# A change to a kernel

A Trainium2 kernel in raw Bass. Each change is traced through the code before it is run; then its result is given, and at the end why.

## The inputs

From the reference program:

~~~python
D_MODEL = 1024
BATCH = 1
SEQ = 2048
DEPTH = 1
DEC_BATCH = 8
DEC_SEQ = 8
PAST_LEN = 4096
PAGE_SIZE = 128
HD = 64
N_ATT_HEADS = D_MODEL // 128
ATT_WIDTH = N_ATT_HEADS * HD
MLSTM_HEADS = 4
MLSTM_WIDTH = D_MODEL - ATT_WIDTH
MLSTM_HD = MLSTM_WIDTH // MLSTM_HEADS
ROT_DIM = HD // 4
ROPE_THETA = 500000.0
DILATED = ((128, 1), (512, 4), (2048, 16))
MAX_WINDOW = 2048
BLOCK = 128
CONV_W = 4
CHUNK = 128
D_FF = 4 * D_MODEL
EPS = 1e-6
IN_SIZES = (ATT_WIDTH, ATT_WIDTH, ATT_WIDTH, 2 * MLSTM_WIDTH, MLSTM_WIDTH, MLSTM_WIDTH, 2 * MLSTM_HEADS)
IN_COLS = sum(IN_SIZES)
IN_SPLITS = tuple(int(s) for s in np.cumsum(IN_SIZES)[:-1])
kernel_name = 'dilated_swa_mlstm_hybrid_step'
_drawn_inputs = setup_inputs
def setup_inputs(seed: int = 0) -> dict:
    key = jax.random.key(seed)
    ks = jax.random.split(key, 20)
    nrm = jax.random.normal
    wb = min(MAX_WINDOW, PAST_LEN)
    f_bias = jnp.linspace(3.0, 6.0, MLSTM_HEADS, dtype=jnp.float32)[None, :] + 0.1 * nrm(ks[9], (DEPTH, MLSTM_HEADS))
    i_bias = 0.1 * nrm(ks[10], (DEPTH, MLSTM_HEADS))
    return {
        'x_prompt': nrm(ks[0], (BATCH, SEQ, D_MODEL), jnp.float32),
        'x_sample': nrm(ks[1], (DEC_BATCH, DEC_SEQ, D_MODEL), jnp.float32),
        'cache_win_k': nrm(ks[2], (DEPTH, DEC_BATCH, wb, N_ATT_HEADS, HD), jnp.float32),
        'cache_win_v': nrm(ks[3], (DEPTH, DEC_BATCH, wb, N_ATT_HEADS, HD), jnp.float32),
        'state_conv': nrm(ks[4], (DEPTH, DEC_BATCH, CONV_W - 1, 2 * MLSTM_WIDTH), jnp.float32),
        'state_C': 0.2 * nrm(ks[5], (DEPTH, DEC_BATCH, MLSTM_HEADS, MLSTM_HD, MLSTM_HD), jnp.float32),
        'state_n': 0.2 * nrm(ks[6], (DEPTH, DEC_BATCH, MLSTM_HEADS, MLSTM_HD), jnp.float32),
        'state_m': jax.random.uniform(ks[7], (DEPTH, DEC_BATCH, MLSTM_HEADS), jnp.float32, 0.0, 4.0),
        'norm1_g': 1.0 + 0.01 * nrm(ks[8], (DEPTH, D_MODEL)),
        'w_in': nrm(ks[11], (DEPTH, D_MODEL, IN_COLS)) * D_MODEL ** -0.5,
        'b_gate': jnp.concatenate([i_bias, f_bias], axis=-1),
        'w_conv': nrm(ks[12], (DEPTH, CONV_W, 2 * MLSTM_WIDTH)) * CONV_W ** -0.5,
        'b_conv': 0.01 * nrm(ks[13], (DEPTH, 2 * MLSTM_WIDTH)),
        'mh_norm_g': 1.0 + 0.01 * nrm(ks[14], (DEPTH, MLSTM_WIDTH)),
        'w_out': nrm(ks[15], (DEPTH, D_MODEL, D_MODEL)) * D_MODEL ** -0.5,
        'norm2_g': 1.0 + 0.01 * nrm(ks[16], (DEPTH, D_MODEL)),
        'w_up': nrm(ks[17], (DEPTH, D_MODEL, D_FF)) * D_MODEL ** -0.5,
        'w_down': nrm(ks[18], (DEPTH, D_FF, D_MODEL)) * D_FF ** -0.5,
        'norm_f_g': 1.0 + 0.01 * nrm(ks[19], (D_MODEL,)),
    }
def setup_inputs(seed=0):
    import zlib
    import numpy as np
    out = dict(_drawn_inputs(seed))
    spreads = {}
    factors = {'norm1_g': 2.942,
     'mh_norm_g': 45.689,
     'norm2_g': 32.355,
     'norm_f_g': 32.677,
     'b_conv': 8.0}
    for name, (base, spread) in spreads.items():
        noise = np.random.default_rng([zlib.crc32(name.encode()), seed]).standard_normal(out[name].shape)
        drawn = base * np.exp(spread * noise) if base else spread * noise
        out[name] = __import__('jax').numpy.asarray(drawn.astype(out[name].dtype))
    for name, factor in factors.items():
        out[name] = (out[name] * factor).astype(out[name].dtype)
    return out
~~~

## The kernel

This version passes the check below. Parts that the changes do not touch are left out, as marked.

~~~python
import numpy as np
import concourse.bass as bass
from concourse import mybir
from contextlib import ExitStack
F32 = mybir.dt.float32
F32R = mybir.dt.float32r
BF16 = mybir.dt.bfloat16
ALU = mybir.AluOpType
ACT = mybir.ActivationFunctionType
AX = mybir.AxisListType
P = 128
D = 1024
KC = D // P
SEQ = 2048
DEC_B, DEC_T = 8, 8
NS = DEC_B * DEC_T
NT = SEQ + NS
TILES = SEQ // P + 1
ROWS = TILES * P
H, HD = 8, 64
# ... lines 21 to 24 left out
DFF = 4 * D
WB = 2048
EPS = 1e-6
NEG = -1.0e30
NCH = SEQ // P
QK, KK, VK, OB, VB = range(5)
# ... lines 31 to 33 left out
REC_AT = SHARED_AT + 2184
# ... lines 35 to 39 left out
        self.eng, self.sem, self.n, self.moved = eng, sem, 0, 0
# ... lines 41 to 45 left out
    def link(self, ins):
        self.mark(ins)
        self.wait()
# ... lines 49 to 52 left out
        self.chain, self.trips, self.per = chain, trips, per
# ... lines 54 to 57 left out
        self.chain.moved = i * self.per
# ... lines 59 to 62 left out
        self.chain.n = self.start + self.trips * self.per
        self.chain.moved = 0
        return self.fori.__exit__(*e)
class Norm:
    def __init__(self, nc, sem, tag, rows_of, xb, xn, small, gain, hi, lo, tr, ident):
        self.nc, self.rows_of, self.xb, self.xn, self.small, self.gain = nc, rows_of, xb, xn, small, gain
        self.hi, self.lo, self.tr, self.ident = hi, lo, tr, ident
        self.x_in = [sem(f"{tag}_x_in{s}") for s in range(2)]
        self.ssq, self.var, self.root, self.xn_ready, self.turned, self.hi_ready, self.lo_ready = (
            sem(f"{tag}_{n}") for n in ("ssq", "var", "root", "xn", "turned", "hi", "lo"))
    def load(self, sp, T, s, first):
        if not first:
            sp.wait_ge(self.xn_ready, T - 1)
        sp.dma_start(self.xb[:, s], self.rows_of(T)).then_inc(self.x_in[s], 16)
    def act_stats(self, act, T, s, half, first):
        act.wait_ge(self.x_in[s], 16 * half + 16)
        if not first:
            act.wait_ge(self.turned, T - 1)
        q = self.small
        self.nc.scalar.activation(self.xn[:, s], self.xb[:, s], ACT.Square,
                                  accum_out=q[:, s, 0:1]).then_inc(self.ssq, 1)
        act.wait_ge(self.var, T + 1)
        self.nc.scalar.activation(q[:, s, 2:3], q[:, s, 1:2], ACT.Ln).then_inc(self.root, 1)
        act.wait_ge(self.root, 2 * T + 1)
        self.nc.scalar.activation(q[:, s, 3:4], q[:, s, 2:3], ACT.Exp, scale=-0.5).then_inc(self.root, 1)
    def dve_scale(self, dve, chain, T, s):
        v, q = self.nc.vector, self.small
        dve.wait_ge(self.ssq, T + 1)
        v.tensor_scalar(q[:, s, 1:2], q[:, s, 0:1], 1.0 / D, EPS, ALU.mult, ALU.add).then_inc(self.var, 1)
        dve.wait_ge(self.root, 2 * T + 2)
        chain.link(v.tensor_tensor(q[:, s, 4:5], q[:, s, 3:4], q[:, s, 3:4], ALU.mult))
        chain.link(v.tensor_tensor(q[:, s, 5:6], q[:, s, 4:5], q[:, s, 1:2], ALU.mult))
        chain.link(v.tensor_scalar(q[:, s, 6:7], q[:, s, 5:6], -0.5, 1.5, ALU.mult, ALU.add))
        chain.link(v.tensor_tensor(q[:, s, 7:8], q[:, s, 6:7], q[:, s, 3:4], ALU.mult))
        v.scalar_tensor_tensor(self.xn[:, s], self.xb[:, s], q[:, s, 7:8], self.gain[:],
                               ALU.mult, ALU.mult).then_inc(self.xn_ready, 1)
    def pe_turn(self, pe, T, s, first):
        pe.wait_ge(self.xn_ready, T + 1)
        if not first:
            pe.wait_ge(self.lo_ready, T - 1)
        for k in range(KC):
            last = self.nc.tensor.transpose(self.tr[2 * s + k // 4][:, (k % 4) * P:(k % 4 + 1) * P],
                                            self.xn[:, s, k * P:(k + 1) * P], self.ident[:])
        last.then_inc(self.turned, 1)
    def act_hi(self, act, T, s, col):
        act.wait_ge(self.turned, T + 1)
        for half in range(2):
            last = self.nc.scalar.activation(self.hi[:, 4 * half:4 * half + 4, bass.ds(col, P)],
                                             self.tr[2 * s + half][:].rearrange("p (k c) -> p k c", k=4), ACT.Copy)
        last.then_inc(self.hi_ready, 1)
    def dve_lo(self, dve, T, s, col):
        dve.wait_ge(self.hi_ready, T + 1)
        for half in range(2):
            last = self.nc.vector.tensor_tensor(
                self.lo[:, 4 * half:4 * half + 4, bass.ds(col, P)],
                self.tr[2 * s + half][:].rearrange("p (k c) -> p k c", k=4),
                self.hi[:, 4 * half:4 * half + 4, bass.ds(col, P)].bitcast(F32), ALU.subtract)
        last.then_inc(self.lo_ready, 1)
    def sync_group(self, sp, n, between=None):
# ... lines 122 to 156 left out
    def pe_group(self, pe, n, after=None):
# ... lines 158 to 168 left out
        ins = nc.tensor.matmul(out, al, bh, start=False, stop=(k == n - 1))
# ... lines 170 to 172 left out
def project(K):
    nc, sem = K.nc, K.sem
    GT0, GN = (0, 8), (8, 9)
    SPLIT = 8 * P
    W = KC * 512
    RAW_AT = 3 * W + 2 * D
    ACC_AT = RAW_AT + 2 * (4 + SPLIT)
    with ExitStack() as ctx:
        def sb(name, shape, dt=F32):
            return ctx.enter_context(nc.sbuf_tensor("p1_" + name, shape, dt))
        hT_hi = sb("hT_hi", [P, KC, 9 * P], F32R)
        hT_lo = sb("hT_lo", [P, KC, 9 * P], F32R)
        def front(name, at, shape, dt=F32):
# ... lines 186 to 191 left out
        xb = front("xb", 3 * W, [P, 2, D])
        staged = K.place("p1_staged", 0, [P, 2 * NCH, AW])
        wq_raw = xb[:, 1]
        xn = sb("xn", [P, 2, D])
        small = sb("small", [P, 2, 8])
# ... lines 197 to 207 left out
        acc = front("acc", ACC_AT, [P, 2, SPLIT + NS])
# ... lines 209 to 215 left out
        bank = [ctx.enter_context(nc.psum_tensor(f"p1_bank{i}", [P, 512], F32)) for i in range(8)]
        ident = K.ident
        wq_in, wt_in, hi_half, lo_half = sem("p1_wq_in"), sem("p1_wt_in"), sem("p1_hi_half"), sem("p1_lo_half")
        gain_in = sem("p1_gain_in")
        const_in, hi_ready, lo_ready = sem("p1_const_in"), sem("p1_w_hi"), sem("p1_w_lo")
# ... lines 221 to 229 left out
        xv = K.x.rearrange("(t p) d -> t p d", p=P)
        norm = Norm(nc, sem, "p1", lambda T: xv[T], xb, xn, small, gain, hT_hi, hT_lo,
# ... lines 232 to 245 left out
        def _(sp):
# ... lines 247 to 252 left out
            def load_tile(x):
                n, src = x // 2, K.win[KK] if x % 2 else K.proj[QK]
                rows = src[P * n:P * (n + 1)]
                if x % 2:
                    rows = rows.rearrange("(e u) c -> u e c", u=16)
                sp.dma_start(staged[:, x], rows).then_inc(staged_in, 16)
            for g in range(2):
# ... lines 260 to 264 left out
                base = 13 * g
# ... lines 266 to 304 left out
        def _(pool):
# ... lines 306 to 308 left out
            def lo(E, dst, hi, src):
# ... lines 310 to 317 left out
            for g in range(2):
                base = 13 * g
# ... lines 320 to 336 left out
        def _(act):
# ... lines 338 to 378 left out
            def keep(g, b, t, slot):
# ... lines 380 to 384 left out
                dst = K.win[b] if b in (KK, VK) and T < SEQ // P else K.proj[b]
                act.dma_start(dst[T * P:(T + 1) * P, :], stage[:, slot]).then_inc(stage_out[slot], 16)
            def store_gates(g):
                for q, w in enumerate(GW[g]):
                    act.wait_ge(gate_ready, 2 * g + q + 1)
                    for kind in range(2):
                        src = stage[MH * kind:MH * (kind + 1), q, 0:w]
                        if w == 512:
                            dst = K.gate_rows[kind].rearrange("(c h) p -> h c p", h=MH)[:, 8 * g + 4 * q:8 * g + 4 * q + 4]
                            src = src.rearrange("h (c p) -> h c p", p=P)
                        else:
                            dst = K.gate_sample[kind].rearrange("(b h) t -> h b t", h=MH)
# ... lines 397 to 659 left out
        self.K, self.bank = K, bank
# ... lines 661 to 684 left out
        K, s, t = self.K, self.s, self.t
# ... lines 686 to 691 left out
        K, nc, s, t = self.K, self.K.nc, self.s, self.t
# ... lines 693 to 700 left out
        K, nc, s = self.K, self.K.nc, self.s
# ... lines 702 to 709 left out
        K, nc, s, t = self.K, self.K.nc, self.s, self.t
# ... lines 711 to 720 left out
        K, nc, s, t = self.K, self.K.nc, self.s, self.t
# ... lines 722 to 736 left out
        A, s, t = self.K.nc.scalar.activation, self.s, self.t
# ... lines 738 to 744 left out
        A, s, t, own = self.K.nc.scalar.activation, self.s, self.t, self.own
# ... lines 746 to 750 left out
        own.mark(A(self.WTI, self.MP, ACT.Exp, bias=self.NGT))
# ... lines 752 to 754 left out
        chain = self.chain = Chain(dve, s["own"])
# ... lines 756 to 762 left out
        s, chain = self.s, self.chain
# ... lines 764 to 768 left out
        s, t, chain = self.s, self.t, self.chain
# ... lines 770 to 779 left out
        K, s, RP = self.K, self.s, self.RP
# ... lines 781 to 800 left out
        self.at = {}
# ... lines 802 to 848 left out
def mix_prompt(K):
    nc, sem = K.nc, K.sem
# ... lines 851 to 853 left out
    T = Slots()
    with ExitStack() as ctx:
        def sb(name, shape, dt=F32):
            return ctx.enter_context(nc.sbuf_tensor("mx_" + name, shape, dt))
# ... lines 858 to 988 left out
        def _(pool):
            g_ = nc.gpsimd
# ... lines 991 to 1054 left out
        def _(act):
            A = nc.scalar.activation
            nc.scalar.preload_act_table_set(LN_EXP)
            for n in range(NCH):
                act.wait_ge(s["staged_turned"], 2 * n + 1)
                A(qT[:, :, P * n:P * (n + 1)], opening[2 * n % 8].rearrange("p (c t) -> p c t", t=P), ACT.Copy,
                  scale=HD ** -0.5).then_inc(s["q_out"], 1)
# ... lines 1062 to 1079 left out
            for g in range(T.count + 5):
                for m in T.pieces(g, "x"):
                    act.wait_ge(s["hh"], m)
                    for e in range(2):
                        act.wait_ge(s["made"], T.made(("x", m, e)))
                        for k in range(2):
                            h = 2 * e + k
                            ins = A(num[:, h], rot[T.bank(("x", m, e))][:, VW * k:VW * (k + 1)], ACT.Copy,
                                    scale=K.tab_p[:, 1, MH * m + h:MH * m + h + 1])
# ... lines 1089 to 1191 left out
                v.tensor_tensor(sm[:, 8], sm[:, 7], sm[:, 4], ALU.mult).then_inc(s["scale"], 1)
# ... lines 1193 to 1209 left out
        def _(pe):
# ... lines 1211 to 1238 left out
            def turn(g):
# ... lines 1240 to 1246 left out
            def values(g):
# ... lines 1248 to 1251 left out
                for i, group in enumerate(T.values(g)):
                    out = open_group(group)
                    for x in range(4):
                        h = 4 * (y if blocks == 2 else i) + x
                        for b in range(blocks):
                            for r in (0, 64):
                                at = P * (blocks * (4 * i + x) + b) + r
# ... lines 1259 to 1299 left out
class OutHead:
    def __init__(self, K):
        place, sem = K.place, K.sem
        self.K = K
        self.w_hi = place("out_w_hi", 0, [P, KC, D], F32R)
        at = REC_AT
# ... lines 1306 to 1311 left out
        at = 8192
# ... lines 1313 to 1318 left out
        self.xn = place("out_xn", at + 9216, [P, D])
        self.small = place("out_small", at + 10240, [P, 8])
# ... lines 1321 to 1329 left out
    def load(self, sp, t):
        K, p, rows = self.K, t % 2, slice(t * P, (t + 1) * P)
        sp.dma_start(self.pt[p][:], K.parts[:, rows, :].rearrange("a p (h c) -> p a h c", h=H)).then_inc(self.tile_in[p], 16)
        sp.dma_start(self.mb[p][:], K.mix[rows, AW:D]).then_inc(self.tile_in[p], 16)
# ... lines 1334 to 1371 left out
        place, sem = K.place, K.sem
        self.hT_hi = place("mlp_hT_hi", TOP, [P, KC, 6 * P], F32R)
        self.hT_lo = place("mlp_hT_lo", TOP + 6144, [P, KC, 6 * P], F32R)
        self.gain2 = place("mlp_gain2", TOP + 12288, [P, D])
# ... lines 1376 to 1378 left out
        self.wu_in, self.wu_hi_ready, self.wu_lo_ready = sem("mlp_wu_in"), sem("mlp_wu_hi"), sem("mlp_wu_lo")
# ... lines 1380 to 1384 left out
def sample_tables():
# ... lines 1386 to 1404 left out
    rows = P // DEC_T
# ... lines 1406 to 1411 left out
class Turns:
# ... lines 1413 to 1428 left out
    def turned(self, kind, b, i):
# ... lines 1430 to 1445 left out
def mix_sample(K):
    nc, sem = K.nc, K.sem
# ... lines 1448 to 1451 left out
    T = Turns()
    with ExitStack() as ctx:
        def sb(name, shape, dt=F32):
            return ctx.enter_context(nc.sbuf_tensor("sm_" + name, shape, dt))
        O = K.out
# ... lines 1457 to 1494 left out
        bank = [ctx.enter_context(nc.psum_tensor(f"sm_bank{i}", [P, 512], F32)) for i in range(8)]
# ... lines 1496 to 1589 left out
        def rows(x):
# ... lines 1591 to 1773 left out
        def _(pe):
            mm, tp = nc.tensor.matmul, nc.tensor.transpose
            ident = K.ident
# ... lines 1777 to 1780 left out
            def keys(b, ci):
                p = b % 2
                for x in range(4 * ci, 4 * ci + 4):
                    dst = open_group("k", b, x)
# ... lines 1785 to 1808 left out
            def second_half(b):
                p = b % 2
                pe.wait_ge(s["exps"], b + 1)
                for i in range(4):
                    dst = open_group("p", b, i)
# ... lines 1814 to 1887 left out
def project_out(K):
    nc, sem = K.nc, K.sem
    NP = SEQ // P
    HEAD = 6
    with ExitStack() as ctx:
        O, M = K.out, K.to_mlp
        xt, xn, small, xg = O.xt, O.xn, O.small, O.xg
        bank = [ctx.enter_context(nc.psum_tensor(f"out_bank{i}", [P, 512], F32)) for i in range(8)]
        x_in = [sem(f"out_x_in{q}") for q in range(3)]
        rows_in = sem("out_rows_in")
        x2_out = M.x2_out
        turned, hi_ready, lo_ready, prod_mm, added = (sem("out_" + n) for n in ("turned", "hi", "lo", "prod_mm", "added"))
        gain_in, ssq, var, root, newton, gained, scaled, n_turned, n_hi, n_lo = (
            sem("out_n_" + n) for n in ("gain_in", "ssq", "var", "root", "newton", "gained", "scaled", "turned", "hi", "lo"))
        block = ctx.enter_context(nc.Block(no_gpsimd_drain=True))
        xv = K.x.rearrange("(t p) d -> t p d", p=P)
# ... lines 1904 to 1906 left out
        def _(sp):
            def load_x(t):
                sp.dma_start(xt[t % 3][:], xv[t]).then_inc(x_in[t % 3], 16)
# ... lines 1910 to 1930 left out
        def _(pool):
# ... lines 1932 to 1939 left out
            g.tensor_tensor(M.wu_lo0[:], M.wu_raw[:], M.wu_hi0[:].bitcast(F32), ALU.subtract).then_inc(M.wu_lo_ready, 1)
        @block.scalar
        def _(act):
            A = nc.scalar.activation
            nc.scalar.preload_act_table_set(LN_EXP)
            def hi(t):
                p, w = t % 2, width(t)
                act.wait_ge(turned, t + 1)
# ... lines 1948 to 1956 left out
            def norm_hi(n):
                p = (n + 1) % 2
                act.wait_ge(n_turned, n + 1)
                for e in range(2):
                    ins = A(M.hT_hi[:, 4 * e:4 * e + 4, P * n:P * (n + 1)],
                            bank[2 * p + e][:].rearrange("p (k c) -> p k c", k=4), ACT.Copy)
                ins.then_inc(n_hi, 1)
            hi(0)
            O.exp(act, 1)
            for t in range(NP + 2):
                if 0 <= t - 1 < HEAD:
                    n = t - 1
                    act.wait_ge(added, 2 * n + 2)
                    if n:
                        act.wait_ge(n_turned, n)
                    A(xn[:], xt[n % 3][:], ACT.Square, accum_out=small[:, 0:1]).then_inc(ssq, 1)
# ... lines 1973 to 1976 left out
                if 0 <= t - 1 < HEAD:
                    n = t - 1
                    act.wait_ge(var, n + 1)
                    A(small[:, 2:3], small[:, 1:2], ACT.Ln).then_inc(root, 1)
                    act.wait_ge(root, 2 * n + 1)
                    A(small[:, 3:4], small[:, 2:3], ACT.Exp, scale=-0.5).then_inc(root, 1)
# ... lines 1983 to 1986 left out
                if 0 <= t - 1 < HEAD:
                    n = t - 1
                    act.wait_ge(newton, n + 1)
                    act.wait_ge(gained, n + 1)
                    A(xn[:], xg[:], ACT.Copy, scale=small[:, 7:8]).then_inc(scaled, 1)
                if t == HEAD + 5:
                    act.wait_ge(M.wu_in, 16)
                    A(M.wu_hi0[:], M.wu_raw[:], ACT.Copy).then_inc(M.wu_hi_ready, 1)
        @block.vector
        def _(dve):
# ... lines 1997 to 1999 left out
            def lo(t):
# ... lines 2001 to 2006 left out
                ins.then_inc(lo_ready, 1)
            def add(t):
                rows, x = width(t), xt[t % 3]
                dve.wait_ge(x_in[t % 3], 16 * (t // 3) + 16)
                for e in range(2):
                    dve.wait_ge(prod_mm, 2 * t + e + 1)
                    v.tensor_tensor(x[0:rows, 512 * e:512 * e + 512], x[0:rows, 512 * e:512 * e + 512],
                                    bank[4 + 2 * (t % 2) + e][0:rows, :], ALU.add).then_inc(added, 1)
            def norm_lo(n):
                p = (n + 1) % 2
                dve.wait_ge(n_hi, n + 1)
                for e in range(2):
                    ins = v.tensor_tensor(M.hT_lo[:, 4 * e:4 * e + 4, P * n:P * (n + 1)],
                                          bank[2 * p + e][:].rearrange("p (k c) -> p k c", k=4),
                                          M.hT_hi[:, 4 * e:4 * e + 4, P * n:P * (n + 1)].bitcast(F32), ALU.subtract)
                ins.then_inc(n_lo, 1)
            def inverse_root(n):
                q = small
                dve.wait_ge(root, 2 * n + 2)
# ... lines 2026 to 2028 left out
                if n:
                    dve.wait_ge(scaled, n)
                v.tensor_tensor(q[:, 7:8], q[:, 6:7], q[:, 3:4], ALU.mult).then_inc(newton, 1)
# ... lines 2032 to 2035 left out
            for t in range(NP + 2):
                if 0 <= t - 1:
                    add(t - 1)
                if t + 2 < NP:
                    O.shift(dve, chain, t + 2)
                if 0 <= t - 1 < HEAD:
                    dve.wait_ge(ssq, t)
                    v.tensor_scalar(small[:, 1:2], small[:, 0:1], 1.0 / D, EPS, ALU.mult, ALU.add).then_inc(var, 1)
                if 0 <= t - 2 < HEAD:
                    norm_lo(t - 2)
# ... lines 2046 to 2049 left out
                if t + 1 <= NP:
                    lo(t + 1)
        @block.tensor
        def _(pe):
            def turn(t):
# ... lines 2055 to 2059 left out
                if t >= 2:
                    pe.wait_ge(lo_ready, t - 1)
                if 0 <= t - 3 < HEAD:
                    pe.wait_ge(n_lo, t - 2)
                for k in range(KC):
                    m = (O.ma if k < 4 else O.mb)[p]
                    ins = nc.tensor.transpose(bank[2 * p + k // 4][:, (k % 4) * P:(k % 4) * P + w],
                                              m[0:w, (k % 4) * P:(k % 4 + 1) * P], K.ident[0:w, 0:w])
                ins.then_inc(turned, 1)
            def norm_turn(n):
                p = (n + 1) % 2
                pe.wait_ge(scaled, n + 1)
                pe.wait_ge(lo_ready, n + 2)
                for k in range(KC):
                    ins = nc.tensor.transpose(bank[2 * p + k // 4][:, (k % 4) * P:(k % 4 + 1) * P],
                                              xn[:, k * P:(k + 1) * P], K.ident[:])
                ins.then_inc(n_turned, 1)
            def products(t, e):
# ... lines 2078 to 2081 left out
                if e == 0:
                    pe.wait_ge(lo_ready, t + 1)
# ... lines 2084 to 2088 left out
            turn(0)
            for t in range(NP + 1):
                products(t, 0)
                if t + 1 <= NP:
                    turn(t + 1)
                products(t, 1)
                if 0 <= t - 1 < HEAD:
                    norm_turn(t - 1)
def mlp(K):
    nc, sem = K.nc, K.sem
    GT0, GN = (0, 6, 12), (6, 6, 5)
    PIECE = (3 * P, 3 * P, 2 * P + NS // 2)
    FB = DFF // 256
    G = len(GN)
    with ExitStack() as ctx:
        def sb(name, shape, dt=F32):
            return ctx.enter_context(nc.sbuf_tensor("mlp_" + name, shape, dt))
        M = K.to_mlp
        hT_hi, hT_lo, gain2, wu_raw = M.hT_hi, M.hT_lo, M.gain2, M.wu_raw
        xb = sb("xb", [P, 2, D])
        xn = sb("xn", [P, 2, D])
        small = sb("small", [P, 2, 8])
        gain_f = sb("gain_f", [P, D])
        wd_raw = sb("wd_raw", [P, 2, D])
        wu_hi = [M.wu_hi0, sb("wu_hi1", [P, KC, 256], F32R)]
        wu_lo = [M.wu_lo0, sb("wu_lo1", [P, KC, 256], F32R)]
        wd_hi = [sb(f"wd_hi{s}", [P, 2, D], F32R) for s in range(2)]
        wd_lo = [sb(f"wd_lo{s}", [P, 2, D], F32R) for s in range(2)]
        u2 = xn[:].rearrange("p s d -> p (s d)")[:, 0:2 * 6 * P].rearrange("p (m c) -> p m c", m=2)
        u_hi = [sb(f"u_hi{s}", [P, 2, 6 * P], F32R) for s in range(2)]
        u_lo = [sb(f"u_lo{s}", [P, 2, 6 * P], F32R) for s in range(2)]
        acc = sb("acc", [P, 6, D])
        fin = sb("fin", [P, 8, 6])
        assert nc.sbuf_base <= K.front_at + 4 * TOP
        bank = [ctx.enter_context(nc.psum_tensor(f"mlp_bank{i}", [P, 512], F32)) for i in range(8)]
        acc_in, y_out, copied = sem("mlp_acc_in"), sem("mlp_y_out"), sem("mlp_copied")
        wu_in, wu_hi_ready, wu_lo_ready = M.wu_in, M.wu_hi_ready, M.wu_lo_ready
        wd_in, wd_hi_ready, wd_lo_ready = sem("mlp_wd_in"), sem("mlp_wd_hi"), sem("mlp_wd_lo")
        up_mm, u2_ready, u_hi_ready, u_lo_ready = sem("mlp_up_mm"), sem("mlp_u2"), sem("mlp_u_hi"), sem("mlp_u_lo")
# ... lines 2128 to 2138 stand in the diff
            CB = (WB - DEC_T) // 6
            def load_up(E, f):
# ... lines 2141 to 2161 stand in the diff
                    load_down(1, 1)
                def copy(i, j):
                    for name in ("k", "v"):
                        sp.dma_start(K.o[f"win_{name}_sample"][0].rearrange("b s h d -> b s (h d)")[i, CB * (2 * g + j):CB * (2 * g + j + 1), :],
                                     K.ins["cache_" + name][i, DEC_T + CB * (2 * g + j):DEC_T + CB * (2 * g + j + 1), :])\
                            .then_inc(copied, 16)
                def step(i, j, up=None, down=None):
                    f = 2 * i + j
                    copy(i, j)
                    if up is not None:
                        sp.wait_ge(wu_lo_ready, f + (FB * g + 3))
                        load_up(0, up)
                    if down is not None:
                        sp.wait_ge(wd_lo_ready, f + (FB * g + 2))
# ... lines 2176 to 2189 stand in the diff
            g_ = nc.gpsimd
            def split_up(E, s):
                pool.wait_ge(wu_hi_ready, E + 1)
                g_.tensor_tensor(wu_lo[s][:], wu_raw[:], wu_hi[s][:].bitcast(F32), ALU.subtract).then_inc(wu_lo_ready, 1)
            def split_down(E, s):
                pool.wait_ge(wd_hi_ready, E + 1)
                g_.tensor_tensor(wd_lo[s][:], wd_raw[:], wd_hi[s][:].bitcast(F32), ALU.subtract).then_inc(wd_lo_ready, 1)
            def split_u(g, E, s):
                w = PIECE[g]
                for k in range(4):
                    m, q = k // 2, k % 2
                    pool.wait_ge(u_hi_ready, 4 * E + k + 1)
# ... lines 2202 to 2209 stand in the diff
                    E = f + FB * g
                    if up:
                        split_up(E + 2, j)
                    if down:
                        split_down(E + 1, 1 - j)
                    if u:
                        split_u(g, E + 1, 1 - j)
                with pool.Fori(0, 7) as i:
                    for j in range(2):
# ... lines 2219 to 2225 stand in the diff
            nc.scalar.preload_act_table_set(LN_EXP)
            def round_up(E, s, used=True):
                act.wait_ge(wu_in, 16 * E + 16)
                if used:
                    act.wait_ge(up_mm, 4 * E - 4)
                A(wu_hi[s][:], wu_raw[:], ACT.Copy).then_inc(wu_hi_ready, 1)
            def round_down(E, s, used=None):
                act.wait_ge(wd_in, 16 * E + 16)
                if used is not None:
                    act.wait_ge(down_mm, used)
                A(wd_hi[s][:], wd_raw[:], ACT.Copy).then_inc(wd_hi_ready, 1)
            def round_u(g, E, s, used=None):
# ... lines 2238 to 2240 left out
                def relu(k):
                    m, q = k // 2, k % 2
                    act.wait_ge(up_mm, 4 * E + k + 1)
                    if not (isinstance(E, int) and E == 0):
                        act.wait_ge(u_lo_ready, 4 * E + (k - 3))
                    A(u2[:, m, w * q:w * q + w], bank[k][:, 0:w], ACT.Relu).then_inc(relu_done, 1)
                relu(0)
                for k in range(4):
# ... lines 2249 to 2253 left out
                    A(u_hi[s][:, m, cols], u2[:, m, cols], ACT.Copy).then_inc(u_hi_ready, 1)
            def final(g):
                n = GN[g]
                for t in range(n):
                    act.wait_ge(summed, DB[g] + (FB - 1) * n + t + 1)
                    if t >= 2:
                        act.wait_ge(f_ssq, GT0[g] + t - 1)
                    A(xn[:, t % 2], acc[:, t], ACT.Square, accum_out=fin[:, 0, t:t + 1]).then_inc(f_ssq, 1)
                act.wait_ge(f_var, g + 1)
                A(fin[:, 2, 0:n], fin[:, 1, 0:n], ACT.Ln).then_inc(f_root, 1)
                act.wait_ge(f_root, 2 * g + 1)
                A(fin[:, 3, 0:n], fin[:, 2, 0:n], ACT.Exp, scale=-0.5).then_inc(f_root, 1)
                for t in range(n):
                    T = GT0[g] + t
# ... lines 2268 to 2279 stand in the diff
                round_u(g, FB * g, 0)
                def step(f, j, up=True, down=True, u=True):
                    E = f + FB * g
                    past = GN[g] * f + DB[g]
                    if up:
                        round_up(E + 2, j)
                    if down:
                        round_down(E + 1, 1 - j, past)
                    if u:
                        round_u(g, E + 1, 1 - j, past)
                with act.Fori(0, 7) as i:
                    for j in range(2):
# ... lines 2292 to 2308 stand in the diff
            v = nc.vector
            chain = Chain(dve, own)
            def square(g, E):
                w = PIECE[g]
                for k in range(4):
                    m, q = k // 2, k % 2
                    dve.wait_ge(relu_done, 4 * E + k + 1)
                    v.tensor_tensor(u2[:, m, w * q:w * q + w], u2[:, m, w * q:w * q + w], u2[:, m, w * q:w * q + w],
                                    ALU.mult).then_inc(u2_ready, 1)
            def add(g, f, tiles=None):
                n = GN[g]
                for t in tiles or range(n):
                    rows = P if GT0[g] + t < TILES - 1 else NS
                    done = n * f + (DB[g] + t)
                    dve.wait_ge(down_mm, done + 1)
                    if not (isinstance(f, int) and f == 0):
                        dve.wait_ge(summed, n * f + DB[g])
                    for e in range(2):
                        ins = v.tensor_tensor(acc[0:rows, t, 512 * e:512 * e + 512], acc[0:rows, t, 512 * e:512 * e + 512],
                                              bank[4 + 2 * (t % 2) + e][0:rows, :], ALU.add)
                    ins.then_inc(summed, 1)
            def final(g):
                n = GN[g]
                q = fin[:, :, 0:n]
                dve.wait_ge(gain_f_in, 16)
                dve.wait_ge(f_ssq, GT0[g] + n)
                v.tensor_scalar(q[:, 1], q[:, 0], 1.0 / D, EPS, ALU.mult, ALU.add).then_inc(f_var, 1)
                dve.wait_ge(f_root, 2 * g + 2)
                chain.link(v.tensor_tensor(q[:, 4], q[:, 3], q[:, 3], ALU.mult))
                chain.link(v.tensor_tensor(q[:, 5], q[:, 4], q[:, 1], ALU.mult))
                chain.link(v.tensor_scalar(q[:, 6], q[:, 5], -0.5, 1.5, ALU.mult, ALU.add))
# ... lines 2340 to 2345 stand in the diff
                square(g, FB * g)
                dve.wait_ge(acc_in, 16 * g + 16)
                square(g, FB * g + 1)
                add(g, 0)
                square(g, FB * g + 2)
                add(g, 1)
                with dve.Fori(1, 7) as i:
                    for j in range(2):
# ... lines 2354 to 2372 stand in the diff
            def up(g, E, s):
                w = PIECE[g]
                pe.wait_ge(wu_lo_ready, E + 1)
                for k in range(4):
                    m, q = k // 2, k % 2
                    if not (isinstance(E, int) and E == 0):
                        pe.wait_ge(relu_done, 4 * E + (k - 3))
# ... lines 2380 to 2385 stand in the diff
                pe.wait_ge(u_lo_ready, 4 * f + (4 * FB * g + 4))
                for t in range(n):
                    w = P if GT0[g] + t < TILES - 1 else NS
                    done = n * f + (DB[g] + t)
                    if not (isinstance(f, int) and f == 0 and t < 2):
                        pe.wait_ge(summed, done - 1 if t else done)
                    for e in range(2):
                        split_products(nc, bank[4 + 2 * (t % 2) + e][0:w, :],
# ... lines 2394 to 2413 stand in the diff
def mixers(K):
    with ExitStack() as ctx:
        def sb(name, shape):
            return ctx.enter_context(K.nc.sbuf_tensor("shared_" + name, shape, F32))
        K.k_first = K.place("k_first", 0, [P, 12, AW])
        K.C = sb("C", [P, MH, MD + 1])
        K.qs, K.knew = sb("qs", [NS, AW]), sb("knew", [NS, AW])
        K.mq, K.mkk = sb("mq", [P, MH, NS]), sb("mkk", [P, MH, NS])
        K.n32 = sb("n32", [DEC_B * MH, MD])
        K.state_out, K.mix_out = K.sem("state_out"), K.sem("mix_out")
        K.to_mlp = MlpHead(K)
        K.mlp_sems = K.sem_count()
        K.out = OutHead(K)
# ... lines 2427 to 2431 left out
INPUTS = [
    ("x", (ROWS, D)), ("norm1_g", (D,)), ("rot", (P, 2, TILES, 2 * ROT)), ("w_gate", (P, KC, 8)), ("b_gate", (8,)),
# ... lines 2434 to 2438 left out
    ("mh_norm_g", (MW,)), ("w_out", (P, KC, D)), ("norm2_g", (D,)),
    ("w_up", (16, P, KC, 256)), ("w_down", (16, P, 2, D)), ("norm_f_g", (D,)),
]
OUTPUTS = [
    ("y_prompt", (1, SEQ, D)), ("y_sample", (DEC_B, DEC_T, D)),
# ... lines 2444 to 2450 left out
def hybrid_step(nc, ins, outs, debug=None):
    K = Kernel()
    K.nc, K.o = nc, outs
    K.x, K.norm1_g, K.rot, K.w_gate, K.b_gate = (ins[n] for n in ("x", "norm1_g", "rot", "w_gate", "b_gate"))
    K.w_conv, K.b_conv, K.k_scale, K.state_conv = (ins[n] for n in ("w_conv", "b_conv", "k_scale", "state_conv"))
    K.w_qk, K.w_tok, K.ins = ins["w_qk"], ins["w_tok"], ins
    K.new_conv_prompt = outs["conv_prompt"].rearrange("a b w c -> (a b w) c")
    K.new_conv_sample = outs["conv_sample"].rearrange("a b w c -> (a b w) c")
# ... lines 2459 to 2461 left out
    K.proj = dram("proj", (5, ROWS, AW))
    K.win = {KK: outs["win_k_prompt"].rearrange("a z s h d -> (a z s) (h d)"),
             VK: outs["win_v_prompt"].rearrange("a z s h d -> (a z s) (h d)")}
    K.qkt = dram("qkt", (8, P, NT))
    K.dram = dram
    K.parts = dram("parts", (3, SEQ, H * (HD + 2)))
    K.mix = dram("mix", (ROWS, D))
    K.x2 = dram("x2", (ROWS, D))
    K.gate_rows = dram("gate_rows", (2, NCH * MH, P))
    K.gate_sample = dram("gate_sample", (2, DEC_B * MH, DEC_T))
    K.ng_rows = dram("ng_rows", (NCH * MH, P))
    K.ng_sample = dram("ng_sample", (DEC_B * MH, DEC_T))
    with ExitStack() as ctx:
        stage_sems = []
        def sem(name):
            stage_sems.append(nc.alloc_semaphore(name=name))
            return stage_sems[-1]
        K.sem = sem
        K.ident = ctx.enter_context(nc.sbuf_tensor("ident", [P, P], F32))
        K.tab_p = ctx.enter_context(nc.sbuf_tensor("tab_p", [P, 4, NCH * MH], F32))
        K.tab_s = ctx.enter_context(nc.sbuf_tensor("tab_s", [NS, 4, MH], F32))
        K.wti = ctx.enter_context(nc.sbuf_tensor("wti", [P, (NCH + DEC_B) * MH], F32))
        K.ident_ready, K.ident_value = ctx.enter_context(nc.semaphore("ident_ready")), 2
        with nc.Block(no_gpsimd_drain=True) as block:
            @block.gpsimd
            def _(pool):
                nc.gpsimd.memset(K.ident[:], 0.0).then_inc(K.ident_ready, 1)
                pool.wait_ge(K.ident_ready, 1)
                nc.gpsimd.affine_select(out=K.ident[:], in_=K.ident[:], compare_op=ALU.not_equal, fill=1.0, base=0,
# ... lines 2491 to 2495 left out
        K.end_stage, K.sem_count = end_stage, lambda: len(stage_sems)
        front_at = K.front_at = -(-nc.sbuf_base // 32) * 32
        with nc.sbuf_tensor("front", [P, FRONT], F32):
            K.place = lambda name, at, shape, dt=F32: nc.alloc_sbuf_tensor_at(name, shape, dt, offset=front_at + 4 * at)
# ... lines 2500 to 2554 left out
    ins = {n: nc.dram_tensor("in_" + n, s, F32, kind="ExternalInput").ap() for n, s in INPUTS}
# ... lines 2556 to 2559 left out
~~~

## The check

Each version is built for the chip and then run in the instruction-level simulator with its race detector on. The run must end, and the outputs must be finite and agree with the reference within bounds. A version can fail by a data race, a semaphore race, a deadlock, NaN or inf, wrong values, a read of memory that it has not written, or a refusal by the build. The simulator fills memory that was never written with NaN and refuses most reads of bytes that still belong to an earlier tile. The race detector takes semaphore waits and drains, with what follows from them, as order. Queue order serves between TensorE's matmuls and transposes, except in the row-tile case below; on another engine it does not order a compute instruction's write after an earlier compute instruction's read, whatever the distance. It also counts as data races, when nothing orders them, two engines on one PSUM bank and 32-partition quadrant, reads included; two matmuls from different row tiles of one tiling mode into one bank and quadrant; and two Pool instructions in which different Q7 cores both read or both write the same 16 partitions, the cores being counted from each operand's start partition. A wait on an engine's compute instruction covers its earlier compute instructions. Most reads of SBUF or PSUM bytes last written under another tensor's name are refused, padding included.

## Change 1, to the kernel above

~~~diff
--- before.py
+++ after.py
@@ -2128,11 +2128,14 @@
         relu_done, gain_f_in = sem("mlp_relu"), sem("mlp_gain_f_in")
         down_mm, summed, own = sem("mlp_down_mm"), sem("mlp_summed"), sem("mlp_own")
         f_ssq, f_var, f_root, y_ready = sem("mlp_f_ssq"), sem("mlp_f_var"), sem("mlp_f_root"), sem("mlp_y_ready")
+        f_gained, f_newton = sem("mlp_f_gained"), sem("mlp_f_newton")
         DB = tuple(FB * GT0[g] for g in range(G))
         xv = K.x2.rearrange("(t p) d -> t p d", p=P)
         N0 = GN[0]
-        norm = Norm(nc, sem, "mlp", lambda T: xv[N0 + T], xb, xn, small, gain2, hT_hi, hT_lo,
-                    bank[0:4], K.ident)
+        x_in = [sem(f"mlp_n_x_in{p}") for p in range(2)]
+        ssq, var, root, newton, gained, scaled, n_turned, n_hi, n_lo = (
+            sem("mlp_n_" + n) for n in ("ssq", "var", "root", "newton", "gained", "scaled", "turned", "hi", "lo"))
+        TURNS = {(14, 3): 0, (14, 5): 1, (15, 0): 2, (15, 1): 3, (15, 2): 4, (15, 3): 5}
         block = ctx.enter_context(nc.Block(no_gpsimd_drain=True))
         @block.sync
         def _(sp):
@@ -2141,21 +2144,27 @@
                 sp.dma_start(wu_raw[:], K.ins["w_up"][f]).then_inc(wu_in, 16)
             def load_down(E, f):
                 sp.dma_start(wd_raw[:], K.ins["w_down"][f]).then_inc(wd_in, 16)
+            def load_x(T):
+                if T >= 2:
+                    sp.wait_ge(scaled, T - 1)
+                sp.dma_start(xb[:, T % 2], xv[N0 + T]).then_inc(x_in[T % 2], 16)
             for g in range(G):
                 if g == 0:
+                    sp.wait_ge(wu_lo_ready, 1)
+                    load_up(1, 1)
+                    load_down(0, 0)
                     sp.dma_start(gain_f[:], K.ins["norm_f_g"].partition_broadcast(P)).then_inc(gain_f_in, 16)
                     for q in range(3):
                         sp.wait_ge(M.x2_out[q], 16 * (6, 6, 5)[q])
                 else:
                     for T in range(GT0[g] - N0 + 2, GT0[g] - N0 + GN[g]):
-                        norm.load(sp, T, T % 2, False)
+                        load_x(T)
+                    sp.wait_ge(wd_lo_ready, FB * g + 1)
+                    load_down(0, 1)
                     sp.wait_ge(y_out, 16 * GT0[g])
                 sp.dma_start(acc[:, 0:GN[g]], K.x2[GT0[g] * P:(GT0[g] + GN[g]) * P, :].rearrange("(t p) d -> p t d", p=P))\
                     .then_inc(acc_in, 16)
                 if g == 0:
-                    load_down(0, 0)
-                    sp.wait_ge(wu_lo_ready, 1)
-                    load_up(1, 1)
                     sp.wait_ge(wu_lo_ready, 2)
                     load_up(2, 2)
                     sp.wait_ge(wd_lo_ready, 1)
@@ -2176,14 +2185,14 @@
                         load_down(0, down)
                 if g < G - 1:
                     for T in (GT0[g + 1] - N0, GT0[g + 1] - N0 + 1):
-                        norm.load(sp, T, T % 2, g == 0)
+                        load_x(T)
                 with sp.Fori(0, 6) as i:
                     for j in range(2):
                         step(i, j, 2 * i + j + 3, 2 * i + j + 2)
                 for f in range(12, FB):
                     more = g < G - 1
                     step(f // 2, f % 2, (f + 3) % FB if more or f + 3 < FB else None,
-                         (f + 2) % FB if more or f + 2 < FB else None)
+                         (f + 2) % FB if f + 2 < FB or (more and f + 2 == FB) else None)
             sp.wait_ge(copied, 16 * 2 * G * FB)
         @block.gpsimd
         def _(pool):
@@ -2202,8 +2211,8 @@
                     cols = slice(w * q, w * q + w)
                     g_.tensor_tensor(u_lo[s][:, m, cols], u2[:, m, cols], u_hi[s][:, m, cols].bitcast(F32),
                                      ALU.subtract).then_inc(u_lo_ready, 1)
+            split_up(1, 1)
             split_down(0, 0)
-            split_up(1, 1)
             for g in range(G):
                 split_u(g, FB * g, 0)
                 def step(f, j, up=True, down=True, u=True):
@@ -2219,7 +2228,16 @@
                         step(2 * i + j, j)
                 more = g < G - 1
                 step(14, 0, up=more)
-                step(15, 1, up=more, down=more, u=False)
+                step(15, 1, up=more, down=False, u=False)
+                if more:
+                    for T in range(GT0[g + 1] - N0, GT0[g + 1] - N0 + GN[g + 1]):
+                        pool.wait_ge(ssq, T + 1)
+                        g_.tensor_tensor(xb[:, T % 2], xb[:, T % 2], gain2[:], ALU.mult).then_inc(gained, 1)
+                    split_down(FB * (g + 1), 0)
+                else:
+                    for t in range(GN[g]):
+                        pool.wait_ge(f_ssq, GT0[g] + t + 1)
+                        g_.tensor_tensor(acc[:, t], acc[:, t], gain_f[:], ALU.mult).then_inc(f_gained, 1)
         @block.scalar
         def _(act):
             A = nc.scalar.activation
@@ -2268,12 +2286,53 @@
                     act.wait_ge(y_ready, T + 1)
                     dst = K.o["y_prompt"][0, T * P:(T + 1) * P, :] if T < TILES - 1 else K.o["y_sample"].rearrange("b t d -> (b t) d")
                     act.dma_start(dst, acc[0:(P if T < TILES - 1 else NS), t]).then_inc(y_out, 16)
+            def squares(T):
+                p = T % 2
+                act.wait_ge(x_in[p], 16 * (T // 2 + 1))
+                if T >= 2:
+                    act.wait_ge(n_turned, T - 1)
+                A(xn[:, p], xb[:, p], ACT.Square, accum_out=small[:, p, 0:1]).then_inc(ssq, 1)
+            def roots(T):
+                p = T % 2
+                act.wait_ge(var, T + 1)
+                A(small[:, p, 2:3], small[:, p, 1:2], ACT.Ln).then_inc(root, 1)
+                act.wait_ge(root, 2 * T + 1)
+                A(small[:, p, 3:4], small[:, p, 2:3], ACT.Exp, scale=-0.5).then_inc(root, 1)
+            def norm_hi(T, at):
+                act.wait_ge(n_turned, T + 1)
+                for e in range(2):
+                    ins = A(hT_hi[:, 4 * e:4 * e + 4, P * at:P * (at + 1)],
+                            bank[2 * (T % 2) + e][:].rearrange("p (k c) -> p k c", k=4), ACT.Copy)
+                ins.then_inc(n_hi, 1)
+            def last_tiles():
+                g = G - 1
+                n, T0, base = GN[g], GT0[g], 2 * g
+                def scaled_out(t):
+                    T, rows = T0 + t, P if T0 + t < TILES - 1 else NS
+                    act.wait_ge(f_newton, t + 1)
+                    act.wait_ge(f_gained, t + 1)
+                    A(acc[:, t], acc[:, t], ACT.Copy, scale=fin[:, 7, t:t + 1]).then_inc(y_ready, 1)
+                    act.wait_ge(y_ready, T + 1)
+                    dst = K.o["y_prompt"][0, T * P:(T + 1) * P, :] if T < TILES - 1 else K.o["y_sample"].rearrange("b t d -> (b t) d")
+                    act.dma_start(dst, acc[0:rows, t]).then_inc(y_out, 16)
+                for t in range(n):
+                    act.wait_ge(summed, DB[g] + (FB - 1) * n + t + 1)
+                    if t >= 2:
+                        act.wait_ge(f_ssq, T0 + t - 1)
+                    A(xn[:, t % 2], acc[:, t], ACT.Square, accum_out=fin[:, 0, t:t + 1]).then_inc(f_ssq, 1)
+                    act.wait_ge(f_var, g + t + 1)
+                    A(fin[:, 2, t:t + 1], fin[:, 1, t:t + 1], ACT.Ln).then_inc(f_root, 1)
+                    act.wait_ge(f_root, base + 2 * t + 1)
+                    A(fin[:, 3, t:t + 1], fin[:, 2, t:t + 1], ACT.Exp, scale=-0.5).then_inc(f_root, 1)
+                    if t:
+                        scaled_out(t - 1)
+                scaled_out(n - 1)
             for g in range(G):
                 if g == 0:
                     for q in range(3):
                         act.wait_ge(M.x2_out[q], 16 * (6, 6, 5)[q])
+                    round_up(1, 1, False)
                     round_down(0, 0)
-                    round_up(1, 1, False)
                 else:
                     final(g - 1)
                     act.wait_ge(f_ssq, GT0[g])
@@ -2292,17 +2351,25 @@
                         step(2 * i + j, j)
                 more = g < G - 1
                 step(14, 0, up=more)
-                step(15, 1, up=more, down=more, u=False)
+                step(15, 1, up=more, down=False, u=False)
                 if more:
                     T0, n = GT0[g + 1] - N0, GN[g + 1]
                     act.wait_ge(u_lo_ready, 4 * FB * (g + 1))
-                    norm.act_stats(act, T0, T0 % 2, T0 // 2, g == 0)
+                    squares(T0)
+                    roots(T0)
                     for T in range(T0, T0 + n):
                         if T + 1 < T0 + n:
-                            norm.act_stats(act, T + 1, (T + 1) % 2, (T + 1) // 2, T + 1 < 2)
-                        norm.act_hi(act, T, T % 2, (T - T0) * P)
-            act.wait_ge(u_lo_ready, 4 * FB * G)
-            final(G - 1)
+                            squares(T + 1)
+                        act.wait_ge(newton, T + 1)
+                        act.wait_ge(gained, T + 1)
+                        A(xn[:, T % 2], xb[:, T % 2], ACT.Copy, scale=small[:, T % 2, 7:8]).then_inc(scaled, 1)
+                        if T > T0:
+                            norm_hi(T - 1, T - 1 - T0)
+                        if T + 1 < T0 + n:
+                            roots(T + 1)
+                    norm_hi(T0 + n - 1, n - 1)
+                    round_down(FB * (g + 1), 0, DB[g] + GN[g] * 15)
+            last_tiles()
             act.wait_ge(y_out, 16 * TILES)
         @block.vector
         def _(dve):
@@ -2340,6 +2407,32 @@
                 chain.link(v.tensor_tensor(q[:, 7], q[:, 6], q[:, 3], ALU.mult))
                 for t in range(n):
                     v.scalar_tensor_tensor(acc[:, t], acc[:, t], q[:, 7, t:t + 1], gain_f[:], ALU.mult, ALU.mult).then_inc(y_ready, 1)
+            def norm_root(T):
+                q = small[:, T % 2]
+                dve.wait_ge(ssq, T + 1)
+                v.tensor_scalar(q[:, 1:2], q[:, 0:1], 1.0 / D, EPS, ALU.mult, ALU.add).then_inc(var, 1)
+                dve.wait_ge(root, 2 * T + 2)
+                chain.link(v.tensor_tensor(q[:, 4:5], q[:, 3:4], q[:, 3:4], ALU.mult))
+                chain.link(v.tensor_tensor(q[:, 5:6], q[:, 4:5], q[:, 1:2], ALU.mult))
+                chain.link(v.tensor_scalar(q[:, 6:7], q[:, 5:6], -0.5, 1.5, ALU.mult, ALU.add))
+                v.tensor_tensor(q[:, 7:8], q[:, 6:7], q[:, 3:4], ALU.mult).then_inc(newton, 1)
+            def norm_lo(T, at):
+                dve.wait_ge(n_hi, T + 1)
+                for e in range(2):
+                    ins = v.tensor_tensor(hT_lo[:, 4 * e:4 * e + 4, P * at:P * (at + 1)],
+                                          bank[2 * (T % 2) + e][:].rearrange("p (k c) -> p k c", k=4),
+                                          hT_hi[:, 4 * e:4 * e + 4, P * at:P * (at + 1)].bitcast(F32), ALU.subtract)
+                ins.then_inc(n_lo, 1)
+            def last_root(t):
+                g = G - 1
+                q = fin[:, :, t:t + 1]
+                dve.wait_ge(f_ssq, GT0[g] + t + 1)
+                v.tensor_scalar(q[:, 1], q[:, 0], 1.0 / D, EPS, ALU.mult, ALU.add).then_inc(f_var, 1)
+                dve.wait_ge(f_root, 2 * g + 2 * t + 2)
+                chain.link(v.tensor_tensor(q[:, 4], q[:, 3], q[:, 3], ALU.mult))
+                chain.link(v.tensor_tensor(q[:, 5], q[:, 4], q[:, 1], ALU.mult))
+                chain.link(v.tensor_scalar(q[:, 6], q[:, 5], -0.5, 1.5, ALU.mult, ALU.add))
+                v.tensor_tensor(q[:, 7], q[:, 6], q[:, 3], ALU.mult).then_inc(f_newton, 1)
             for g in range(G):
                 if g:
                     final(g - 1)
@@ -2354,19 +2447,28 @@
                         square(g, 2 * i + j + (FB * g + 1))
                         add(g, 2 * i + j)
                 square(g, FB * g + 15)
-                add(g, 14)
                 if g == G - 1:
-                    add(g, 15)
-                else:
-                    T0, n = GT0[g + 1] - N0, GN[g + 1]
-                    norm.dve_scale(dve, chain, T0, T0 % 2)
+                    add(g, 14)
                     for t in range(GN[g]):
                         add(g, 15, (t,))
-                        if t + 1 < n:
-                            norm.dve_scale(dve, chain, T0 + t + 1, (T0 + t + 1) % 2)
-                        if t < n:
-                            norm.dve_lo(dve, T0 + t, (T0 + t) % 2, t * P)
-            final(G - 1)
+                        if t:
+                            last_root(t - 1)
+                    last_root(GN[g] - 1)
+                    continue
+                T0, n = GT0[g + 1] - N0, GN[g + 1]
+                add(g, 14, (0, 1))
+                norm_root(T0)
+                add(g, 14, (2, 3))
+                norm_root(T0 + 1)
+                add(g, 14, (4,))
+                norm_lo(T0, 0)
+                add(g, 14, (5,))
+                for t in range(GN[g]):
+                    if t + 2 < n:
+                        norm_root(T0 + t + 2)
+                    if t + 1 < n:
+                        norm_lo(T0 + t + 1, t + 1)
+                    add(g, 15, (t,))
         @block.tensor
         def _(pe):
             pe.wait_ge(K.ident_ready, K.ident_value)
@@ -2380,6 +2482,14 @@
                     split_products(nc, bank[k][:, 0:w],
                                    [(wu_hi[s][:, c, m * P:(m + 1) * P], wu_lo[s][:, c, m * P:(m + 1) * P],
                                      hT_hi[:, c, w * q:w * q + w], hT_lo[:, c, w * q:w * q + w]) for c in range(KC)], up_mm)
+            def norm_turn(T):
+                p = T % 2
+                pe.wait_ge(scaled, T + 1)
+                if T >= 2:
+                    pe.wait_ge(n_lo, T - 1)
+                for k in range(KC):
+                    ins = nc.tensor.transpose(bank[2 * p + k // 4][:, (k % 4) * P:(k % 4 + 1) * P], xn[:, p, k * P:(k + 1) * P], K.ident[:])
+                ins.then_inc(n_turned, 1)
             def down(g, f, s, turn=False):
                 n = GN[g]
                 pe.wait_ge(wd_lo_ready, f + (FB * g + 1))
@@ -2394,20 +2504,24 @@
                                        [(u_hi[s][:, m, t * P:t * P + w], u_lo[s][:, m, t * P:t * P + w],
                                          wd_hi[s][:, m, 512 * e:512 * e + 512], wd_lo[s][:, m, 512 * e:512 * e + 512])
                                         for m in range(2)], down_mm if e else None)
-                    if turn and t < GN[g + 1]:
-                        T = GT0[g + 1] - N0 + t
-                        norm.pe_turn(pe, T, T % 2, T < 2)
+                    if turn and TURNS.get((f, t), GN[g + 1]) < GN[g + 1]:
+                        if (f, t) == (14, 3):
+                            pe.wait_ge(relu_done, 4 * FB * (g + 1))
+                        norm_turn(GT0[g + 1] - N0 + TURNS[f, t])
             for g in range(G):
                 if g:
-                    pe.wait_ge(norm.lo_ready, GT0[g] - N0 + GN[g])
+                    pe.wait_ge(n_lo, GT0[g] - N0 + GN[g])
                 up(g, FB * g, 0)
                 up(g, FB * g + 1, 1)
                 down(g, 0, 0)
-                with pe.Fori(0, 7) as i:
+                with pe.Fori(0, 6) as i:
                     for j in range(2):
                         up(g, 2 * i + j + (FB * g + 2), j)
                         down(g, 2 * i + j + 1, 1 - j)
-                pe.wait_ge(relu_done, 4 * FB * (g + 1))
+                up(g, FB * g + 14, 0)
+                down(g, 13, 1)
+                up(g, FB * g + 15, 1)
+                down(g, 14, 0, turn=g < G - 1)
                 down(g, 15, 1, turn=g < G - 1)
 class Kernel:
     pass
~~~

### Trace

**Step 1. The hunks in order.**
- Semaphores: `Norm` is dropped; `x_in`, nine `mlp_n_*`, `f_gained`, `f_newton` and the `TURNS` map appear.
- sp: `load_up(1,1)` and `load_down(0,0)` move ahead of the `x2_out` waits; `load_x` fills `xb`; the second down block of the next group moves to the group head.
- Pool: the two opening splits swap; gain multiplies on `xb`, then `split_down(FB*(g+1),0)`; at the end, gain multiplies on `acc`.
- act: `squares`, `roots`, `norm_hi`, `last_tiles` (`xn`, `small`, `hT_hi`, `fin`, `acc`); `round_down` leaves step 15; the final `u_lo_ready` wait goes.
- DVE: `norm_root`, `norm_lo`, `last_root`; add 14 is split up.
- PE: `norm_turn` into banks 0-3; the loop is 6 trips plus four unrolled calls.

**Step 2. Early weight loads.** Does `wd_raw`, now written before the `x2_out` waits, lie under rows still being stored? Counted in floats from the front: `xb` 0-2048, `xn` to 4096, `small` to 4112, `gain_f` to 5136, `wd_raw` 5136-7184. That falls inside `out_w_hi` (0-8192), a matmul operand of the previous block; the other `out_` placements start at 8192 or above. The store sources in `xt` are therefore not touched. `wu_hi1` crosses 8192, but act writes it only after its own `x2_out` waits. `wu_raw` is reloaded after `wu_lo_ready` 1. The sp, act and Pool orders agree: up 1, then down 0.

**Step 3. Weight counters across a group.** Loads of down blocks: f = 12 and 13 bring blocks 14 and 15; f = 14 has `f + 2 == FB` and loads 0'; f = 15 loads none. Block 1' comes from `load_down(0, 1)` after `wd_lo_ready` 16g+17. Act's `round_down(FB*(g+1), 0, DB[g] + GN[g]*15)` waits for down 14, the last user of slot 0. Pool's split follows. At g+1, step f = 0 does block 16g+17 in slot 1, with past = `DB[g+1]`, every earlier down. sp then waits for 16(g+1)+2, which that split supplies. Each block is loaded, rounded and split once, in one order. `load_up` at f = 15 needs 16g+18, supplied by Pool step 15.

**Step 4. PE indices.** Six trips give ups 2..13 and downs 1..12. The tail is up 14 in slot 0, down 13 in slot 1, up 15 in slot 1, down 14 in slot 0, down 15 in slot 1, the same slots as before. For g = 1 the next group has 5 tiles, so `TURNS[(15,3)] = 5` is not below 5 and is skipped.

**Step 5. Does down 14 deadlock with the turns?** Group 0, n = 6.
- Act finishes relu of E = 15 needing only down 13, then `round_up(17,1)`, `u_lo_ready` 64, `squares(0)`, `roots(0)`.
- DVE does `add(14,(0,1))`, then `norm_root(0)`; Pool does `gained` 1 after `split_up(17)`; act scales tile 0.
- PE down t = 3 needs `summed` 86 (14·6 + 2), which the first add gives, then `relu_done` 64 and `scaled` 1. All are reachable.
- t = 5 needs 88, and DVE's `add(14,(2,3))` needs only PE t = 3. Then turn 1 needs `scaled` 2: act first runs `squares(2)`, which needs `n_turned` 1 and `load_x(2)`, which needs `scaled` 1. sp has passed step 15, so it can issue it.
- DVE `norm_lo(0)` needs `n_hi` 1, which act issues after `scaled` 2; its newton was produced earlier. Then add t = 5 lets down 15 start at `summed` 90.

**Step 6. Down 15.** The middle trip t = 2: DVE runs `norm_root(4)` (needs `squares(4)`, needing turn 2 at PE t = 0), then `norm_lo(3)` (needs `scaled` 5 and turn 3 at PE t = 1), then add t = 2. PE turn 4 needs `n_lo` 3 and `scaled` 5. At t = 3, DVE runs `norm_root(5)`; act scales tile 5 and does `norm_hi(4)` from turn 4. PE turn 5 needs `n_lo` 4 and `scaled` 6. At t = 4 DVE does `norm_lo(5)`. No cycle appears; for n = 5 the guards cut one tile consistently.

**Step 7. PSUM banks.** Could a turn meet a reader in its bank? Banks 0-3 are read by relu, drained by the `relu_done` wait at (14,3). Afterwards `norm_turn(T)` waits `n_lo` T-1, i.e. DVE is done with T-2, and DVE read after `n_hi`, so act was done too. For T = 6 and 7 the counts 5 and 6 are already met from group 0, and the `relu_done` wait does the work. The next `up` waits for every `n_lo`. Transposes and downs use different banks.

**Step 8. `xb`, `xn`, `small`.** `load_x(T)` waits `scaled` T-1, after Square, Pool and the scaling of T-2. Pool writes after `ssq`; act scales after `gained`. `xn` aliases `u2`: the first Square follows `u_lo_ready` 4·FB·(g+1), later ones `n_turned` T-1. Scaling over Square's own output is on one engine, yet newton is reached through `ssq`, so the write pair is ordered. `final` then writes `xn` only after the last `norm_hi` waited for all turns. Column reuse in `small` two tiles later passes through `n_turned`, hence `scaled` and newton.

**Step 9. `hT` writes.** `norm_hi` overwrites columns that up 15 read. Its `n_turned` wait covers the earlier PE instructions, and `norm_lo` follows `n_hi`.

**Step 10. The removed `u_lo_ready` wait.** Is `xn` still being read as `u2` when `last_tiles` squares into it? The first Square waits `summed` for add 15 t = 0, which waits `down_mm`, and PE down 15 first waited `u_lo_ready` 4·15+64·2+4 = 192. The order survives by that path.

**Step 11. The last group.** Counters: `f_var` 3+t after two finals, `f_root` 4+2t+1 on act and 4+2t+2 on DVE, `f_ssq` 12+t+1, `f_newton` t+1: all agree. `y_ready` switches from DVE to act at 12, and act already waited for 12 in `final(1)`, so no foreign increment can satisfy a later wait. `gain_f` on Pool has no direct `gain_f_in` wait, but DVE's `final(0)` waited, act waited its `f_var`, and `f_ssq` carries that on. DVE rewriting `fin` columns after its own reads is ordered through `y_ready`, act and `f_ssq`. `acc` passes from add to Square to Pool to act to the store, each with a wait. DVE delays `last_root(t-1)` only behind an add that depends on PE.

**Step 12. Operands.** Pool touches only SBUF, as the Trainium skill's PSUM page requires, with full 128-partition, same-core operands. `scale` takes a `[P,1]` column. SBUF does not grow; semaphores grow by four, and their total cannot be formed from the printed lines.

**Step 13. Weighing.** No fault was found. The riskiest new access is `last_tiles` squaring into `xn` over `u2`, closed by PE's `u_lo_ready` wait through `down_mm` and `summed`. The remaining doubt is the long cross-engine handshake of steps 5 and 6 and the hidden placements. The forecast is a pass.

Verdict before the run: it passes the check (chance of passing: 85 in 100).

### Result

The version passed the check. It also gave the right result on a Trainium2 chip.

## Why change 1 passed

A near version deadlocked:

~~~text
DeadlockException: Deadlock detected!
simulate(): machine quiescent with 43 timeline(s) still parked — deadlock:
  core 0 I-16620: parked on SemWait { wait: SyncWait { sync_type: semaphore, id: 137, ant_name: Some("mlp_n_scaled"), wait_mode: sem_ge_imm, wait_value: Some(3), wait_reg: None }, receive_overhead_ns: 0 }
  core 0 I-16900: parked on SemWait { wait: SyncWait { sync_type: semaphore, id: 132, ant_name: Some("mlp_n_ssq"), wait_mode: sem_ge_imm, wait_value: Some(4), wait_reg: None }, receive_overhead_ns: 35 }
[cut]
~~~

From that version to this one:

~~~diff
--- before.py
+++ after.py
@@ -2364,8 +2364,8 @@
                         act.wait_ge(gained, T + 1)
                         A(xn[:, T % 2], xb[:, T % 2], ACT.Copy, scale=small[:, T % 2, 7:8]).then_inc(scaled, 1)
+                        if T > T0:
+                            norm_hi(T - 1, T - 1 - T0)
                         if T + 1 < T0 + n:
                             roots(T + 1)
-                        if T > T0:
-                            norm_hi(T - 1, T - 1 - T0)
                     norm_hi(T0 + n - 1, n - 1)
                     round_down(FB * (g + 1), 0, DB[g] + GN[g] * 15)
~~~

The risk is the handshake between the scalar and vector queues while the next group's rows are normalised.

The vector queue runs `norm_root(T0 + 1)`, then `norm_lo(T0, 0)`, and reaches `norm_root(T0 + 2)` only in the following loop. The scalar loop runs `squares(T + 1)`, scales tile T, runs `norm_hi(T - 1, T - 1 - T0)`, and only then `roots(T + 1)`. So in trip T = 1 of group 0 `n_hi` reaches 1 before scalar waits for `var` 3. `norm_lo(0)` can finish, and `norm_root(2)` then supplies that value.

With the two calls swapped, `roots(2)` waits for `var` 3. Vector would raise it in `norm_root(2)`, behind `norm_lo(0)`, which waits for `n_hi` 1, and scalar raises that only after `roots(2)`. The cycle follows from code order: each queue stops at its own unmet wait.

The message fits. `squares(2)` had run, so `ssq` was 3 and Pool's wait for 4 is parked. `scaled` stood at 2, so a wait for 3 is parked: likely `load_x(4)` on sync, since the PE cannot start down 15 before `add(14, (5,))`, itself behind `norm_lo(0)`. The two waits of the cycle, for `var` 3 and for `n_hi` 1, are not in the printed part of the message; the printed code order gives them.

The trace in hindsight. The forecast was right. Step 5 decided it: "DVE `norm_lo(0)` needs `n_hi` 1, which act issues after `scaled` 2". It did not say that `roots(2)` follows that `norm_hi`, the order on which the near version failed, so its reason is incomplete.

Step 8 is false in one phrase, "later ones `n_turned` T-1". `squares(1)` skips that wait through `if T >= 2`, and for T = 7 the wait for 6 is already met in group 0. Both are covered by the earlier `u_lo_ready` wait on the same queue.

Step 2's store sources in `xt` rest on left-out placements. The pass settles, for the simulator, the open doubts over that handshake and the hidden placements; the chip's right result is a separate run. The near version on a chip: not run.

To carry over. When a software pipeline spreads one tile's norm over several in-order queues, write out each queue's order for all the tiles in progress together (here T - 1, T and T + 1), and check that no wait for the next tile's statistics stands ahead of the increment that lets the producer reach them.
